# A change to a kernel

A Trainium2 kernel in raw Bass. Each change is traced through the code before it is run; then its result is given, and at the end why.

## The inputs

From the reference program:

~~~python
D_MODEL = 1024
BATCH = 1
SEQ = 1024
DEPTH = 1
DEC_BATCH = 1
DEC_SEQ = 32
PAST_LEN = 128
CHUNK = 64
HEAD_DIM = 64
CONV_DIM = 256
CONV_K = 3
FOX_HEADS = 8
FOX_DIM = FOX_HEADS * HEAD_DIM
MEM_HEADS = 4
MEM_DIM = MEM_HEADS * HEAD_DIM
N_MEM = 256
MIX_DIM = CONV_DIM + FOX_DIM + MEM_DIM
IN_COLS = 3 * CONV_DIM + 3 * FOX_DIM + FOX_HEADS + MEM_DIM
D_FF = 2816
Q_BLOCK = 128
EPS = 1e-6
F32 = jnp.float32
kernel_name = 'hybrid_streaming_conv_fox_memory_step'
_drawn_inputs = setup_inputs
def setup_inputs(seed: int = 0) -> dict:
    key = jax.random.key(seed)
    ks = jax.random.split(key, 32)
    def nrm(k, shape, scale=1.0):
        return jax.random.normal(k, shape, F32) * scale
    def gain(k, n):
        return 1.0 + 0.02 * jax.random.normal(k, (DEPTH, n), F32)
    return {
        'x_prompt': nrm(ks[0], (BATCH, SEQ, D_MODEL)),
        'x_sample': nrm(ks[1], (DEC_BATCH, DEC_SEQ, D_MODEL)),
        'cache_fox_k': nrm(ks[2], (DEPTH, DEC_BATCH, PAST_LEN, FOX_HEADS, HEAD_DIM)),
        'cache_fox_v': nrm(ks[3], (DEPTH, DEC_BATCH, PAST_LEN, FOX_HEADS, HEAD_DIM)),
        'cache_fox_logf': jax.nn.log_sigmoid(2.0 + nrm(ks[4], (DEPTH, DEC_BATCH, PAST_LEN, FOX_HEADS), 0.5)),
        'state_conv': nrm(ks[5], (DEPTH, DEC_BATCH, CONV_K - 1, CONV_DIM)),
        'cache_mem_k': nrm(ks[6], (DEPTH, DEC_BATCH, N_MEM, MEM_HEADS, HEAD_DIM)),
        'cache_mem_v': nrm(ks[7], (DEPTH, DEC_BATCH, N_MEM, MEM_HEADS, HEAD_DIM)),
        'mem_prompt': nrm(ks[8], (BATCH, N_MEM, D_MODEL)),
        'norm_ffn1': gain(ks[9], D_MODEL),
        'w_ffn1_gate': nrm(ks[10], (DEPTH, D_MODEL, D_FF), D_MODEL ** -0.5),
        'w_ffn1_up': nrm(ks[11], (DEPTH, D_MODEL, D_FF), D_MODEL ** -0.5),
        'w_ffn1_down': nrm(ks[12], (DEPTH, D_FF, D_MODEL), D_FF ** -0.5),
        'norm_mix': gain(ks[13], D_MODEL),
        'w_in': nrm(ks[14], (DEPTH, D_MODEL, IN_COLS), D_MODEL ** -0.5),
        'b_forget': 2.0 + nrm(ks[15], (DEPTH, FOX_HEADS), 0.5),
        'conv_w': nrm(ks[16], (DEPTH, CONV_K, CONV_DIM), CONV_K ** -0.5),
        'conv_b': nrm(ks[17], (DEPTH, CONV_DIM), 0.02),
        'q_norm_fox': gain(ks[18], HEAD_DIM),
        'k_norm_fox': gain(ks[19], HEAD_DIM),
        'q_norm_mem': gain(ks[20], HEAD_DIM),
        'k_norm_mem': gain(ks[21], HEAD_DIM),
        'norm_mem': gain(ks[22], D_MODEL),
        'w_mem_kv': nrm(ks[23], (DEPTH, D_MODEL, 2 * MEM_DIM), D_MODEL ** -0.5),
        'w_out': nrm(ks[24], (DEPTH, MIX_DIM, D_MODEL), MIX_DIM ** -0.5),
        'norm_ffn2': gain(ks[25], D_MODEL),
        'w_ffn2_gate': nrm(ks[26], (DEPTH, D_MODEL, D_FF), D_MODEL ** -0.5),
        'w_ffn2_up': nrm(ks[27], (DEPTH, D_MODEL, D_FF), D_MODEL ** -0.5),
        'w_ffn2_down': nrm(ks[28], (DEPTH, D_FF, D_MODEL), D_FF ** -0.5),
        'norm_final': gain(ks[29], D_MODEL),
    }
def setup_inputs(seed=0):
    import zlib
    import numpy as np
    out = dict(_drawn_inputs(seed))
    spreads = {}
    factors = {'cache_fox_logf': 33.176,
     'norm_ffn1': 4.687,
     'conv_b': 34.477,
     'q_norm_fox': 48.733,
     'k_norm_fox': 7.917,
     'q_norm_mem': 8.0,
     'k_norm_mem': 11.071,
     'norm_mem': 2.786,
     'norm_ffn2': 7.963,
     'norm_final': 8.569,
     'state_conv': 3.53}
    for name, (base, spread) in spreads.items():
        noise = np.random.default_rng([zlib.crc32(name.encode()), seed]).standard_normal(out[name].shape)
        drawn = base * np.exp(spread * noise) if base else spread * noise
        out[name] = __import__('jax').numpy.asarray(drawn.astype(out[name].dtype))
    for name, factor in factors.items():
        out[name] = (out[name] * factor).astype(out[name].dtype)
    return out
~~~

## The kernel

This version passes the check below. Parts that the changes do not touch are left out, as marked.

~~~python
import concourse.bass as bass
import concourse.mybir as mybir
from concourse.alu_op_type import AluOpType as ALU
from contextlib import ExitStack, nullcontext
F32 = mybir.dt.float32
F32R = mybir.dt.float32r
BF16 = mybir.dt.bfloat16
ACT = mybir.ActivationFunctionType
AX = mybir.AxisListType
P = 128
EPS = 1e-6
MASKED = -1e30
EXP_LN_SET = "natural_log_exp_and_others"
SILU_SET = "silu_and_others"
def hybrid_step(nc, i, o):
    D = i["x_prompt"].shape[2]
    SEQ = i["x_prompt"].shape[1]
    DEC = i["x_sample"].shape[1]
    PAST = i["cache_fox_k"].shape[2]
# ... lines 20 to 22 left out
    CONV = i["state_conv"].shape[3]
    FH = i["b_forget"].shape[1]
    FOX = FH * HD
    MEM = i["w_mem_kv"].shape[2] // 2
    T = SEQ + DEC
    KT = D // P
# ... lines 29 to 31 left out
    TILES = [(t * P, min(P, T - t * P)) for t in range((T + P - 1) // P)]
    NT = len(TILES)
    PT = SEQ // P
    NF = DFF // (2 * P)
    HALF, QC = T // 2, T // 4
    NI = 2 * NF
    KEYS = SEQ + PAST + DEC
# ... lines 39 to 44 left out
    with ctx:
        def sb(name, shape, dt=F32, scope=ctx):
            return scope.enter_context(nc.sbuf_tensor(name, shape, dt))
        def sem(name):
            return ctx.enter_context(nc.semaphore(name))
        PS = ctx.enter_context(nc.psum_tensor("banks", [P, 8 * 512], F32))
        def bank(b, n, rows=P):
            return PS[0:rows, 512 * b:512 * b + n]
        raw = sb("w_raw", [P, 4, KT * P])
        ps = ExitStack()
        sb("beside_memory", [P, 3, KT * P], F32, ps)
        memtok1 = sb("mem_by_token", [P, D], F32, ps)
# ... lines 57 to 59 left out
        whi = sb("w_hi", [P, 4, KT * P], F32R)
        wlo = sb("w_lo", [P, 4, KT * P], F32R)
        ident = sb("ident", [P, P])
# ... lines 63 to 80 left out
        HH, HL = (HH0, HH1), (HL0, HL1)
# ... lines 82 to 84 left out
        SS = sb("w_sums", [P, 4, 4 * P], F32, g1)
# ... lines 86 to 96 left out
        VO = sb("v_and_ones", [P, NT + 1, PAIR, P], F32, ax)
# ... lines 98 to 114 left out
        hh = sb("h_hi", [P, KT, T], F32R, ms_)
        hl = sb("h_lo", [P, KT, T], F32R, ms_)
# ... lines 117 to 135 left out
        pastl = sb("past_logf", [P, FH], F32, cs)
# ... lines 137 to 149 left out
        FL = sb("logf_rows", [FH, KEYS], F32, fs)
        FC = sb("F_rows", [FH, KEYS], F32, fs)
        FN = sb("minusF_rows", [FH, KEYS], F32, fs)
# ... lines 153 to 168 left out
        memtok = [raw[:, 3, :], memtok1[:, :]]
# ... lines 170 to 188 left out
        fg = semaphores("forget", "wloaded wsplit proj dve act past turned copied stored")
        W = semaphores("w_mixer", "loaded hi lo")
        CONVS = semaphores("conv", "proj stored state_loaded act dve")
        A = semaphores("att", "ck_loaded cv_loaded minusF_loaded proj squares sums rough nrm vcopied cturned past khi kdve "
                       "qhi qlo tturned tcopied scores smax mturned mcopied keyed expd pv rough_sum mixed stored")
        s_init = sem("attention_constants")
# ... lines 195 to 197 left out
        mp = semaphores("memprep", "loaded scaled act dve turned hi lo")
        fin = semaphores("final", "turned dve act gain stored_a stored_b stored_c")
        row_stored = (fin["stored_a"], fin["stored_b"], fin["stored_c"])
        ITER = {"conv": CONV // P, "fox": FOX // P, "mem": MEM // P}
# ... lines 202 to 212 left out
        def split3(eng, out, w_hi, w_lo, x_hi, x_lo, first, last, added=False):
# ... lines 214 to 219 left out
        PBANK = {"fox": [0, 1, 2, 3, 4, 5, 0, 1, 2], "mem": [0, 1, 2, 3, 4]}
# ... lines 221 to 252 left out
        def key_blocks(kind):
# ... lines 254 to 260 left out
            if kind == "fox":
                ends = [(SEQ, PAST, PT + 1, False), (SEQ + PAST, DEC, PT, True)]
            else:
                ends = [(NMEM + P * e, P, 2 + e, False) for e in range(2)]
            for x, at in enumerate(SAMPLE_AT[kind]):
                j, e = x % 2, x // 2
                kc, kr, vo, diag = ends[e]
                r.insert(n + at, (j, kc, kr, vo, SEQ, DEC, (7, 0)[j], 0, e == 0, e == 1, diag))
            return r
        BLOCKS = {k: key_blocks(k) for k in ("fox", "mem")}
        PARTS = {k: [(n, u[0], u[6], DEC if u[4] == SEQ else 512, 512 * (u[4] // 512))
                     for n, u in enumerate(BLOCKS[k]) if u[9]] for k in BLOCKS}
        HOOK = {"fox": [[t] for t in range(PT)], "mem": [[0, 1], [2, 3], [4, 5], [6, 7]]}
        TURN2 = {"fox": (9, 10), "mem": (3, 3)}
        SBANK = [2, 3, 6]
# ... lines 276 to 281 left out
        NTT = {k: len(TT[k]) for k in TT}
        NB = {k: len(BLOCKS[k]) for k in BLOCKS}
        NSTORED = {"fox": 96, "mem": 48}
        def upto(counts, g):
# ... lines 286 to 291 stand in the diff
        MBANK = 0
        POOL_SUMS = [(0, 1), (0, 1), (1,)]
        def sums_before(n, c):
            return 3 * sum(x < c for x in POOL_SUMS[n])
        TOK_BANK = [3, 4, 5, 7]
        OBANK = [0, 1, 2, 3, 4, 5, 6, 7]
        GSLOT = [0, 1, 2, 3, 4, 5, 6]
        USLOT = [7, 8, 9, 3, 4, 5, 6]
        CHAIN = [0, 1, 2, 0, 1, 2, 1]
# ... lines 301 to 311 left out
        def products(n):
            r = []
            for u in range(NU * n, NU * n + NU):
                zs = RUNS[u][2]
                for which in ("gate", "up"):
                    for x, z in enumerate(zs):
# ... lines 318 to 335 left out
        DBANK = [6, 7, 0, 1, 2, 3, 4, 5]
# ... lines 337 to 341 left out
        def _(sp):
            def load_x(c):
                for t in XG[c]:
                    s, n = TILES[t]
                    src = xp[s:s + n, :] if t < PT else xsm[:, :]
# ... lines 347 to 457 left out
            def load_mixer(v):
                kind, it = MIXER[v]
                src = {"conv": [(w_in, U0), (w_in, C0), (w_in, B0)], "fox": [(w_in, Q0), (w_in, K0), (w_in, V0)],
# ... lines 461 to 511 left out
            def store_tokens(g):
                kind, it = ATTEND[g]
                nt = PT if kind == "fox" else 2
                c = it * P
                last = NTT["fox"] // 2 if kind == "fox" else 1
                sp.wait_ge(A["tcopied"], upto(NTT, g) + last)
                dst = o[f"{kind}_k_prompt"][0, 0].rearrange("(t p) h d -> p t (h d)", p=P)
                sp.dma_start(dst[:, :, c:c + P], ktok[:, 0:nt, :]).then_inc(A["stored"], 16)
                if kind == "fox":
                    dst = o["fox_k_sample"][0, 0].rearrange("p h d -> p (h d)")
                    sp.dma_start(dst[:, c:c + P], ktok[0:DEC, PT, :]).then_inc(A["stored"], 16)
                sp.wait_ge(A["tcopied"], upto(NTT, g + 1))
                dst = o[f"{kind}_v_prompt"][0, 0].rearrange("(t p) h d -> p t (h d)", p=P)
                for j in range(PAIR):
                    sp.dma_start(dst[:, :, c + HD * j:c + HD * j + HD], VO[:, 0:nt, j, half_rows(j)])\
                      .then_inc(A["stored"], 16)
                    if kind == "fox":
                        sample = o["fox_v_sample"][0, 0].rearrange("p h d -> p (h d)")
                        sp.dma_start(sample[:, c + HD * j:c + HD * j + HD], VO[0:DEC, PT, j, half_rows(j)])\
                          .then_inc(A["stored"], 16)
            def load_w_out(b):
                sp.dma_start(raw[:, b % 4, :], w_out[b * P:(b + 1) * P, :]).then_inc(OUT[f"loaded{b % 4}"], 16)
# ... lines 534 to 541 stand in the diff
            sp.wait_ge(fg["dve"], 10)
            sp.dma_start(negF_rows, FN[:, :]).then_inc(fg["stored"], 16)
            sp.wait_ge(fg["stored"], 16)
            sp.wait_ge(fg["turned"], 1)
            load_minusF(0)
            sp.wait_ge(fg["copied"], 5)
            with nc.allow_non_contiguous_dma(reason="8 columns"):
# ... lines 549 to 554 stand in the diff
                    load_mixer(v + 1)
                else:
                    sp.wait_ge(W["lo"], 3 * len(MIXER))
                    for b in range(4):
# ... lines 559 to 566 left out
            sp.wait_ge(A["proj"], upto(NPROJ, NG))
            sp.wait_ge(MIX["stored"], 16 * (KT - 1))
            for b in range(3):
                sp.dma_start(mst[:, b, :], mix_rows[b]).then_inc(MIX[f"loaded{b}"], 16)
# ... lines 571 to 573 left out
            for b in range(3, 7):
                sp.wait_ge(MIX["lo"], b - 2)
                sp.dma_start(mst[:, b % 3, :], mix_rows[b]).then_inc(MIX[f"loaded{b % 3}"], 16)
# ... lines 577 to 591 left out
            sp.dma_start(raw[:, 3, :], i["norm_final"].broadcast_to((P, D))).then_inc(fin["gain"], 16)
            for t in range(NT):
# ... lines 594 to 596 left out
                sp.dma_start(dst, raw[0:n, t % 3, :]).then_inc(row_stored[t % 3], 16)
            for n, done in enumerate(row_stored):
                sp.wait_ge(done, 16 * len(range(n, NT, 3)))
            sp.wait_ge(CONVS["stored"], 32 * ITER["conv"])
            sp.wait_ge(fg["stored"], 48)
        @block.gpsimd
        def _(pool):
            pool.memset(ident[:, :], 0.0).then_inc(s_const, 1)
# ... lines 605 to 614 left out
            for m in (ident, identb):
# ... lines 616 to 619 left out
            def norm_sums(n, c):
# ... lines 621 to 623 left out
                for st, half in enumerate((4, 2)):
# ... lines 625 to 632 left out
            def ffn(n):
                f = FFN
                for g, (z, dh) in enumerate(GROUPS):
                    for p in range(NF):
                        e = 4 * NF * n + NF * g + p
                        pool.wait_ge(f["wd_hi"], e + 1)
                        pool.tensor_tensor(wlo[:, e % 4, :], raw[:, e % 4, :], whi[:, e % 4, :].bitcast(F32), ALU.subtract)\
                            .then_inc(f["wd_lo"], 1)
# ... lines 641 to 647 stand in the diff
                    w_lo(it, b)
            def split_in(v):
                if MIXER[v - 1][0] == "conv":
                    pool.wait_ge(CONVS["proj"], 9 * v)
                else:
                    pool.wait_ge(A["proj"], upto(NPROJ, v - ITER["conv"]))
# ... lines 654 to 660 stand in the diff
                norm_sums(1, c)
            pool.wait_ge(NORM[1]["lo"], 3 * KT)
            pool.memset(wfh[:, :, :].bitcast(F32), 0.0).then_inc(fg["wsplit"], 1)
            pool.memset(wfl[:, :, :].bitcast(F32), 0.0).then_inc(fg["wsplit"], 1)
# ... lines 665 to 668 left out
            pool.tensor_copy(wfh[:, :, 0:FH], wfr[:, :, :]).then_inc(fg["wsplit"], 1)
            pool.wait_ge(fg["wsplit"], 5)
            pool.tensor_tensor(wfl[:, :, 0:FH], wfr[:, :, :], wfh[:, :, 0:FH].bitcast(F32), ALU.subtract)\
# ... lines 672 to 674 left out
            pool.memset(KS2[:, :, :].bitcast(F32), 0.0).then_inc(s_init, 1)
            pool.memset(Q2[:, :, :].bitcast(F32), 0.0).then_inc(s_init, 1)
            for j in range(PAIR):
                pool.memset(VO[:, :, j, half_rows(1 - j)], 1.0).then_inc(s_init, 1)
            pool.wait_ge(s_init, 4)
            for j in range(PAIR):
                pool.memset(KS2[HD * (1 - j):HD * (1 - j) + 1, j, :].bitcast(F32), 1.0).then_inc(s_init, 1)
            pool.wait_ge(s_init, 6)
            split_in(ITER["conv"])
            pool.wait_ge(CONVS["stored"], 32 * ITER["conv"])
            pool.memset(mcol[:, :], 0.0).then_inc(s_init, 1)
            for v in range(ITER["conv"] + 1, len(MIXER)):
                if v == len(MIXER) - ITER["mem"] + 1:
                    for h in range(2):
                        pool.wait_ge(mp["hi"], h + 1)
                        ks = slice(4 * h, 4 * h + 4)
                        pool.tensor_tensor(meml[:, ks, :], memf[h], memh[:, ks, :].bitcast(F32), ALU.subtract)\
                            .then_inc(mp["lo"], 1)
                split_in(v)
            for b in range(KT):
                pool.wait_ge(OUT["hi"], b + 1)
# ... lines 696 to 700 left out
        def _(act):
            def x_copy(t):
                s, n = TILES[t]
                for h in range(2 if t in XG[2] else 1):
                    act.wait_ge(x0["turned"], 2 * t + h + 1)
                    act.activation(xT[:, 4 * h:4 * h + 4, s:s + n],
                                   bank(XBANK[t] + h, 512).rearrange("p (k n) -> p k n", k=4)[:, :, 0:n],
                                   ACT.Copy).then_inc(x0["copied_hi" if h else "copied_lo"], 1)
# ... lines 709 to 738 left out
            def part_hi(which, u, part):
# ... lines 740 to 743 left out
                if part in (1, 3):
                    act.wait_ge(f[f"{which}_sums"], 4 * u + (3 if part == 1 else 4))
                    src = SS[:, 0:2, :] if part == 1 else SS[:, 2:4, :]
                else:
                    act.wait_ge(f[f"{which}_loaded"], 32 * u + 32)
                    at = before + {0: 0, 2: 1, 4: 3}[part]
                    src = r[:, at:at + 1, :]
# ... lines 751 to 874 left out
            def x_ready(c):
                act.wait_ge(x0["copied_lo"], 5 if c < 2 else NT)
                act.wait_ge(x0["copied_hi"], 5 if c < 2 else NT)
            ffn(0, x_ready, lambda: None, lambda: None)
            nc.scalar.preload_act_table_set(EXP_LN_SET)
            def conv_hi(it, b):
# ... lines 881 to 889 stand in the diff
            def conv_step(it):
                L = CONVS
                for p, (s, w, sh, c) in enumerate(CPIECES):
                    col = s - CHUNKS[c][0] + 512 * cbank(it, 3 * c)
                    act.wait_ge(L["proj"], 9 * it + 3 * c + 1)
                    act.activation(cu[:, s:s + w], PS[:, col:col + w], ACT.Copy).then_inc(L["act"], 1)
# ... lines 896 to 903 stand in the diff
            def forget_log():
                act.wait_ge(fg["dve"], 4)
                act.activation(fe[:, :], fe[:, :], ACT.Exp, scale=-1.0).then_inc(fg["act"], 1)
                act.wait_ge(fg["act"], 1)
                act.activation(fe[:, :], fe[:, :], ACT.Ln, bias=onec[0:FH, 0:1]).then_inc(fg["act"], 1)
            def w_out_hi(b):
                act.wait_ge(OUT[f"loaded{b % 4}"], 16 * (b // 4) + 16)
                if b < 4:
                    act.wait_ge(A["proj"], upto(NPROJ, NG))
                    act.activation(whi[:, b, :], raw[:, b, :], ACT.Copy).then_inc(OUT["hi"], 1)
                else:
                    act.wait_ge(A["pv"], upto(NB, NG))
                    act.activation(woh[:, b - 4, :], raw[:, b - 4, :], ACT.Copy).then_inc(OUT["hi"], 1)
            def mix_hi(b):
                if b < KT - 1:
                    act.wait_ge(MIX[f"loaded{b % 3}"], 16 * (b // 3) + 16)
                    src = mst[:, b % 3, :]
                else:
                    act.wait_ge(A["mixed"], 18 * NG)
                    src = mixf[:, :]
                act.activation(hh[:, b, :], src, ACT.Copy).then_inc(MIX["hi"], 1)
            def attend(g):
                kind, it = ATTEND[g]
                proj0, sq0, nrm0, tt0, b0 = (upto(n, g) for n in (NPROJ, NSQ, NRM, NTT, NB))
                def head_rough(m):
# ... lines 929 to 931 left out
                    rough(A["rough"], 2 * n, bank(6 + m % 2, w), hr0[:, m % 2, 0:w])
                def past_keys():
# ... lines 934 to 936 left out
                    act.activation(kT[:, at:at + n], bank(0, n), ACT.Copy).then_inc(A["past"], 1)
                def k_hi():
                    act.wait_ge(A["past"], g + 1)
# ... lines 940 to 950 left out
                def tokens(q):
# ... lines 952 to 954 left out
                    src = bank(b, nt * P, n).rearrange("p (t n) -> p t n", t=nt)
                    if what == "k":
                        act.activation(ktok[0:n, t0:t0 + nt, :], src, ACT.Copy).then_inc(A["tcopied"], 1)
                        return
                    for j in range(PAIR):
                        mm = act.activation(VO[0:n, t0:t0 + nt, j, half_rows(j)], src[:, :, half_rows(j)], ACT.Copy)
                    mm.then_inc(A["tcopied"], 1)
                def maxima(x):
                    act.wait_ge(A["mturned"], 5 * g + x + 1)
                    if x == 0:
                        act.activation(Q2[HD:HD + 1, 0, SEQ:T], PS[HD:HD + 1, 512 * 2:512 * 2 + DEC], ACT.Copy,
                                       scale=-1.0)
                        act.activation(Q2[0:1, 1, SEQ:T], PS[0:1, 512 * 2 + DEC:512 * 2 + 2 * DEC], ACT.Copy,
# ... lines 968 to 971 left out
                    act.activation(Q2[r:r + 1, j, 512 * h:512 * h + 512], PS[r:r + 1, 512 * b:512 * b + 512], ACT.Copy,
                                   scale=-1.0).then_inc(A["mcopied"], 1)
                def exps(n):
# ... lines 975 to 979 left out
                    src = bank(SBANK[n % 3], w, kr)
                    if kind == "fox":
                        act.activation(dst, src, ACT.Exp, bias=Ftok[0:kr, vo, it * PAIR + j:it * PAIR + j + 1])\
                            .then_inc(A["expd"], 1)
                    else:
                        act.activation(dst, src, ACT.Exp).then_inc(A["expd"], 1)
                def sum_rough(x):
# ... lines 987 to 989 left out
                    act.wait_ge(A["mixed"], 18 * g + 3 * x)
                    at = 2 * (6 * g + x)
                    act.activation(lr[r, 0:w], bank(b, w)[r], ACT.Ln).then_inc(A["rough_sum"], 1)
# ... lines 993 to 999 stand in the diff
                    if what == "v":
                        act.activation(vT[:, s:s + w], bank(PBANK[kind][n], w), ACT.Copy).then_inc(A["vcopied"], 1)
                    else:
                        m = NORMED[kind].index(n)
                        if m >= 2:
                            act.wait_ge(A["sums"], sq0 + m - 1)
                        act.activation(hsq[:, m % 2, 0:w], bank(PBANK[kind][n], w), ACT.Square)\
# ... lines 1007 to 1014 stand in the diff
                        for h in range(2):
# ... lines 1016 to 1021 stand in the diff
                        act.wait_ge(A["stored"], upto(NSTORED, g))
                        tokens(0)
                    if kind == "fox" and n == 8:
# ... lines 1025 to 1037 left out
                if g == 0:
                    act.wait_ge(fg["copied"], 5)
# ... lines 1040 to 1055 left out
            for g in range(NG):
                if ATTEND[g] == ("mem", 0):
                    act.wait_ge(mp["loaded"], 32)
                    for t in range(2):
                        if t:
                            act.wait_ge(mp["act"], t)
                        act.activation(memsq[:, :], memtok[t], ACT.Square, accum_out=tiny[:, t:t + 1]).then_inc(mp["act"], 1)
                    act.wait_ge(mp["dve"], 1)
# ... lines 1064 to 1081 left out
        def _(dve):
# ... lines 1083 to 1349 left out
            def forget_sums():
                dve.wait_ge(fg["act"], 2)
                for a, b, n in ((0, 0, SEQ), (SEQ + PAST, SEQ, DEC)):
                    dve.scalar_tensor_tensor(FL[:, a:a + n], fz[:, b:b + n], 0.0, fe[:, b:b + n],
                                             ALU.min, ALU.subtract).then_inc(fg["dve"], 1)
                dve.wait_ge(fg["dve"], 7)
                for a, n in ((0, SEQ), (SEQ, PAST + DEC)):
                    dve.tensor_tensor_scan(FC[:, a:a + n], fone[:, 0:n], FL[:, a:a + n], 0.0, ALU.mult, ALU.add)\
                       .then_inc(fg["dve"], 1)
# ... lines 1359 to 1365 stand in the diff
                dve.tensor_copy(ltok[0:DEC, PT, :], PS[0:DEC, c0 + PT * FH:c0 + NT * FH]).then_inc(fg["copied"], 1)
                c0 += 80
                dve.tensor_copy(Ftok[:, 0:PT, :], PS[:, c0:c0 + PT * FH].rearrange("p (t h) -> p t h", h=FH))\
                   .then_inc(fg["copied"], 1)
                dve.tensor_copy(Ftok[0:DEC, PT, :], PS[0:DEC, c0 + PT * FH:c0 + NT * FH]).then_inc(fg["copied"], 1)
                dve.tensor_copy(Ftok[:, NT, :], PS[:, c0 + NT * FH:c0 + NT * FH + FH]).then_inc(fg["copied"], 1)
            def conv_step(it):
                L = CONVS
                for p, (s, w, sh, c) in enumerate(CPIECES):
                    base = 16 * it + 4 * p
                    def proj(which):
                        b = 512 * cbank(it, 3 * c + which) + s - CHUNKS[c][0]
                        return PS[:, b:b + w]
                    dve.wait_ge(L["proj"], 9 * it + 3 * c + 3)
# ... lines 1380 to 1387 left out
                    dve.tensor_tensor(cin[:, s + sh + 2:s + sh + 2 + w], cu[:, s:s + w], proj(1), ALU.mult)\
# ... lines 1389 to 1396 left out
                    dve.tensor_tensor(mixf[:, s:s + w], cacc[:, s:s + w], proj(2), ALU.mult).then_inc(L["dve"], 1)
            for it in range(ITER["conv"]):
                conv_step(it)
            for c, (s, w) in enumerate(CHUNKS):
                dve.wait_ge(fg["proj"], c + 1)
                dve.tensor_scalar(fz[:, s:s + w], bank(5 + c, w, FH), bfor[:, 0:1], None, ALU.add).then_inc(fg["dve"], 1)
# ... lines 1403 to 1409 stand in the diff
                    b = 512 * TOK_BANK[k // 2] + NMEM * (k % 2)
                    ins = dve.tensor_scalar(memf[k // 4][:, k % 4, :], PS[:, b:b + NMEM], gain[:, 3, k:k + 1], None,
                                            ALU.mult)
                    if k in (3, 7):
                        ins.then_inc(mp["dve"], 1)
            def mix_lo(b):
                src = mst[:, b % 3, :] if b < KT - 1 else mixf[:, :]
                dve.wait_ge(MIX["hi"], b + 1)
                dve.tensor_tensor(hl[:, b, :], src, hh[:, b, :].bitcast(F32), ALU.subtract).then_inc(MIX["lo"], 1)
            def attend(g):
# ... lines 1420 to 1424 left out
                def normed(m):
# ... lines 1426 to 1431 left out
                    rstd(A["nrm"], at, bank(6 + m % 2, w), hr0[:, m % 2, 0:w], hr[:, 0:w])
                    for what, c0, p0, pn in pieces(kind, n):
                        b = 512 * PBANK[kind][n] + p0
                        dve.scalar_tensor_tensor(dst[what][:, c0:c0 + pn], PS[:, b:b + pn], gains[what],
                                                 hr[:, p0:p0 + pn], ALU.mult, ALU.mult).then_inc(A["nrm"], 1)
                def k_twice():
                    dve.wait_ge(A["past"], g + 1)
# ... lines 1439 to 1442 left out
                def k_lo():
                    for j in range(PAIR):
                        dve.wait_ge(A["khi"], 2 * g + j + 1)
                        r = half_rows(j)
                        dve.tensor_tensor(KS2[r, j, 0:KEND[kind]], kT[r, 0:KEND[kind]],
                                          KS1[r, j, 0:KEND[kind]].bitcast(F32), ALU.subtract).then_inc(A["kdve"], 1)
                def q_lo(c):
                    s, w = CHUNKS[c]
                    for j in range(PAIR):
                        dve.wait_ge(A["qhi"], 12 * g + 4 * c + j + 1)
                        r = half_rows(j)
                        dve.tensor_tensor(Q1[half_rows(1 - j), j, s:s + w], qT[r, s:s + w],
                                          Q1[r, j, s:s + w].bitcast(F32), ALU.subtract).then_inc(A["qlo"], 1)
                def smax(n):
# ... lines 1457 to 1462 left out
                    if kind == "fox":
                        if 18 * g + n:
                            dve.wait_ge(A["smax"], 18 * g + n)
                        dve.tensor_tensor_reduce(junk[0:rows, 0:w], PS[0:rows, b:b + w], nF[0:rows, j, k0:k0 + w], 1.0,
                                                 -3e38, ALU.add, ALU.max, m).then_inc(A["smax"], 1)
                    else:
                        dve.reduce_max(m, PS[0:rows, b:b + w], axis=AX.X).then_inc(A["smax"], 1)
                def mixed(x):
# ... lines 1471 to 1475 left out
                    dve.tensor_tensor(lt[l, 0:w], PS[l, b:b + w], lr[l, 0:w], ALU.mult).then_inc(A["mixed"], 1)
                    dve.wait_ge(A["mixed"], at + 1)
                    dve.scalar_tensor_tensor(lt[r, 0:w], lt[l, 0:w], -2.0, lr[l, 0:w], ALU.add, ALU.mult)\
                       .then_inc(A["mixed"], 1)
                    dve.wait_ge(A["mixed"], at + 2)
                    if x == 0:
                        dve.wait_ge(MIX["stored"], 16 * (ITER["conv"] + g))
# ... lines 1483 to 1493 stand in the diff
                    if 1 <= m < 3:
                        q_lo(m - 1)
                    if m == 3:
                        q_lo(2)
# ... lines 1498 to 1504 stand in the diff
                    smax(n)
                for x in range(6):
                    mixed(x)
                    if g == NG - 1 and x < 4:
                        mix_lo(x)
            for g in range(NG):
                if ATTEND[g] == ("mem", 0):
                    dve.wait_ge(mp["act"], 2)
                    dve.tensor_scalar(tiny[:, 2:4], tiny[:, 0:2], 1.0 / D, None, ALU.mult).then_inc(mp["dve"], 1)
                    dve.wait_ge(mp["act"], 4)
                    rstd(mp["dve"], 1, tiny[:, 2:4], tiny[:, 14:16], tiny[:, 12:14])
                    for t in range(2):
                        dve.tensor_scalar(memtok[t], memtok[t], tiny[:, 12 + t:13 + t], None, ALU.mult)\
                           .then_inc(mp["scaled"], 1)
# ... lines 1519 to 1522 left out
            for m in range(3 * KT):
# ... lines 1524 to 1526 left out
                dve.tensor_tensor(xT[:, d, s:s + w], xT[:, d, s:s + w], bank(OBANK[d], w), ALU.add)\
# ... lines 1528 to 1530 left out
            for t in range(NT):
# ... lines 1532 to 1550 left out
        def _(pe):
            pe.wait_ge(s_const, 12)
            def x_turn(t):
# ... lines 1554 to 1559 left out
                for k in range(KT):
                    b = 512 * (XBANK[t] + k // 4) + P * (k % 4)
                    mm = pe.transpose(PS[:, b:b + n], x_tokens(t, n)[:, k * P:(k + 1) * P], ident[0:n, 0:n])
                    if k % 4 == 3:
                        mm.then_inc(x0["turned"], 1)
            def norm_mean(n, c):
                w = CHUNKS[c][1]
                if c not in POOL_SUMS[n]:
                    pe.wait_ge(NORM[n]["squares"], c + 1)
                    for k in range(KT):
                        mm = pe.matmul(bank(MBANK + c, w), onesD[:, :], nsq[:, k, 0:w], start=k == 0,
# ... lines 1571 to 1575 left out
            def product(b, block, x_hi, x_lo, s, w, fresh=None):
                for k in range(KT):
                    if fresh:
                        n, c = fresh
                        pe.wait_ge(NORM[n]["lo"], KT * c + k + 1)
                    ks = slice(k * P, (k + 1) * P)
                    mm = split3(pe, bank(b, w), whi[:, block, ks], wlo[:, block, ks], x_hi[:, k, s:s + w],
                                x_lo[:, k, s:s + w], k == 0, k == KT - 1)
                return mm
            def half_mean(n, c):
# ... lines 1586 to 1588 left out
                for k in range(KT):
                    mm = pe.matmul(bank(4 + c, QC), onesD[:, :], q[:, k, :], start=k == 0, stop=k == KT - 1)
# ... lines 1591 to 1595 left out
            def pair_product(n, which, u, s, z, b0, by_block):
# ... lines 1597 to 1612 left out
                def part(q, kk):
# ... lines 1614 to 1616 left out
                    mm = split3(pe, bank(b0 + CHAIN[q], QC), w_hi[:, 0, ks], w_lo[:, 0, ks], HH[z][:, q, kk, :],
# ... lines 1618 to 1630 left out
            def down_group(n, g):
                f = FFN
                z, dh = GROUPS[g]
                for p in range(NF):
# ... lines 1635 to 1639 left out
                    for j in range(2):
                        for x in range(8):
# ... lines 1642 to 1654 left out
                            mm = split3(pe, bank(DBANK[x], QC), whi[:, e % 4, ws], wlo[:, e % 4, ws],
                                        a[:, 0, j, QC * c:QC * c + QC], a[:, 1, j, QC * c:QC * c + QC], first, last)
                            if last and x < 7:
                                mm.then_inc(f["down_out"], 1)
                    mm.then_inc(f["down_done"], 1)
            def ffn(n):
                for w, (which, u, s, z, b0, first, last) in enumerate(PRODUCTS[n]):
# ... lines 1662 to 1672 left out
            pe.wait_ge(x0["copied_lo"], NT)
            pe.wait_ge(x0["copied_hi"], NT)
            ffn(0)
            def forget_gates():
                pe.wait_ge(fg["wsplit"], 6)
                for c, (s, w) in enumerate(CHUNKS):
                    consumed(ITER["conv"] - 1, c + 1)
                    for k in range(KT):
                        mm = split3(pe, bank(5 + c, w), wfh[:, k, :], wfl[:, k, :], hh[:, k, s:s + w],
# ... lines 1682 to 1689 stand in the diff
                if b == 0:
                    pe.wait_ge(CONVS["act"], 8 * it + 2 * p + 1)
                else:
                    pe.wait_ge(CONVS["dve"], 16 * it + 4 * p + (1 if b == 1 else 4))
            for it in range(ITER["conv"]):
                for c, (s, w) in enumerate(CHUNKS):
# ... lines 1696 to 1700 left out
                    for b in range(3):
                        if it == 0 and b == 1 and c == 0:
                            norm_mean(1, 1)
                        q = 3 * c + b
                        if c == 0:
                            pe.wait_ge(W["lo"], 3 * it + b + 1)
                        if it == 0 and q in (5, 6):
# ... lines 1708 to 1714 stand in the diff
                pe.wait_ge(mp["scaled"], 2)
                for k in range(KT):
                    for t in range(2):
                        b = 512 * TOK_BANK[k // 2] + NMEM * (k % 2) + t * P
                        mm = pe.transpose(PS[:, b:b + P], memtok[t][:, k * P:(k + 1) * P], ident[:, :])
                    if k % 2:
                        mm.then_inc(mp["turned"], 1)
            def attend(g):
                kind, it = ATTEND[g]
                proj0, sq0, nrm0, tt0, b0 = (upto(n, g) for n in (NPROJ, NSQ, NRM, NTT, NB))
                v = ITER["conv"] + g
# ... lines 1726 to 1731 stand in the diff
                    elif g and m == 1:
                        pe.wait_ge(A["mixed"], 18 * (g - 1) + 9)
                    pe.matmul(bank(6 + m % 2, w), onesH[:, :], hsq[:, m % 2, 0:w], start=True, stop=True)\
                      .then_inc(A["sums"], 1)
                def turn_past():
                    pe.wait_ge(A["ck_loaded"], 16 * g + 16)
                    pe.wait_ge(A["nrm"], nrm0 + nrm_count(kind, 0))
                    for t in range(1 if kind == "fox" else 2):
                        mm = pe.transpose(PS[:, t * P:t * P + P], ck[:, t, :], ident[:, :])
                    mm.then_inc(A["cturned"], 1)
                def bank_free(n):
                    b = PBANK[kind][n]
                    if b in PBANK[kind][:n]:
                        pe.wait_ge(A["nrm"], nrm0 + nrm_count(kind, PBANK[kind].index(b)))
                        if b == 0:
# ... lines 1747 to 1755 stand in the diff
                        pe.wait_ge(A["nrm"], nrm0 + NRM["mem"])
                        pe.wait_ge(A["vcopied"], upto(NV, g + 1))
                    elif what == "k":
                        pe.wait_ge(A["nrm"], nrm0 + NRM["fox"])
                    else:
                        pe.wait_ge(A["vcopied"], upto(NV, g) + (2 if t0 == 0 else 3))
                        if t0 == 8:
                            pe.wait_ge(A["tcopied"], tt0 + 1)
                            if g == 0:
                                pe.wait_ge(fg["copied"], 5)
                    for t in range(nt):
                        n = tile_rows(kind, t0 + t)
                        mm = pe.transpose(PS[0:n, 512 * b + t * P:512 * b + t * P + P], tok_source(kind, what, t0 + t),
                                          ident[:, :])
                    mm.then_inc(A["tturned"], 1)
                def scores(n):
# ... lines 1772 to 1775 left out
                    if n == 0:
# ... lines 1777 to 1781 left out
                        if g == 0:
                            pe.wait_ge(s_init, 7)
                    elif n == 1:
                        pe.wait_ge(A["tcopied"], tt0 + (3 if kind == "fox" else 2))
                    else:
                        pe.wait_ge(A["smax"], 18 * g + (n - 1 if n < 10 else n))
                    for c in range(0, w, 512):
                        cw = min(512, w - c)
                        diag = kind == "fox" and c + cw == w
                        mm = pe.matmul(PS[0:rows, base + c:base + c + cw], Q1[:, j, s:s + rows],
                                       KS1[:, j, k0 + c:k0 + c + cw], start=True, stop=not diag)
                        if diag:
                            mm = pe.matmul(PS[0:rows, base + w - rows:base + w], identb[0:rows, 0:rows],
                                           maskb[0:rows, 0:rows], start=False, stop=True)
                    mm.then_inc(A["scores"], 1)
# ... lines 1797 to 1804 left out
                def turn_four(j, h):
# ... lines 1806 to 1809 left out
                    elif h:
                        pe.wait_ge(A["tcopied"], tt0 + NTT[kind])
                    else:
                        pe.wait_ge(A["mcopied"], 5 * g + 1)
                    for t in range(4):
                        mm = turn_max(2 + PT * j + 4 * h + t, (2, 3, 7, 7)[2 * j + h], t * P)
                    mm.then_inc(A["mturned"], 1)
                def keyed(n):
# ... lines 1818 to 1821 left out
                    elif n == len(FULL[kind]):
# ... lines 1823 to 1826 left out
                    dst = PS[0:kr, at:at + w]
                    pe.matmul(dst, KS1[:, j, kc:kc + kr], Q1[:, j, q0:q0 + w], start=True, stop=False)
                    mm = pe.matmul(dst, KS2[:, j, kc:kc + kr], Q2[:, j, q0:q0 + w], start=False, stop=not diag)
                    if diag:
                        mm = pe.matmul(PS[0:kr, at:at + kr], maskb[0:kr, 0:kr], identb[0:kr, 0:kr], start=False, stop=True)
                    mm.then_inc(A["keyed"], 1)
                def weigh(n):
                    j, kc, kr, vo, q0, w, ob, oc, first, last, diag = BLOCKS[kind][n]
                    pe.wait_ge(A["expd"], b0 + n + 1)
                    if n == 0:
                        pe.wait_ge(A["tcopied"], tt0 + NTT[kind])
                    if q0 == SEQ and first:
# ... lines 1839 to 1841 left out
                    pe.matmul(PS[:, 512 * ob + oc:512 * ob + oc + w], VO[0:kr, vo, j, :], PRT[0:kr, (b0 + n) % 4, 0:w],
                              start=first, stop=last, skip_group_check=True).then_inc(A["pv"], 1)
                for n, (what, b, c) in enumerate(PROJ[kind]):
                    s, w = span(kind, n)
                    pe.wait_ge(W["lo"], 3 * v + b + 1)
                    bank_free(n)
                    xh, xl = x.get((kind, what), (hh, hl))
                    if (kind, it) == ("mem", 0) and n == 3:
# ... lines 1850 to 1860 stand in the diff
                    if kind == "fox" and n == 7:
                        turn_tokens(0)
# ... lines 1863 to 1877 stand in the diff
                scores(0)
                scores(1)
                if kind == "fox":
                    turn_tokens(3)
# ... lines 1882 to 1890 left out
                turn_max(1, 2, DEC).then_inc(A["mturned"], 1)
# ... lines 1892 to 1897 left out
                for n in range(NB[kind] + 2):
# ... lines 1899 to 1902 left out
                    if n < len(HOOK[kind]):
                        for t in HOOK[kind][n]:
                            scores(2 + PT + t)
# ... lines 1906 to 1910 left out
            for c, (s, w) in enumerate(CHUNKS):
                for ks in ((0, 1, 2, 3), (4, 5, 6), (7,)):
                    for d in range(KT):
# ... lines 1914 to 1917 left out
                        for k in ks:
# ... lines 1919 to 1923 left out
                            mm = split3(pe, bank(OBANK[d], w), h[:, k % 4, ds], l[:, k % 4, ds], hh[:, k, s:s + w],
# ... lines 1925 to 1932 left out
            for t in range(NT):
# ... lines 1934 to 1937 left out
                for k in range(KT):
                    b = 512 * (2 * (t % 2) + k // 4) + P * (k % 4)
                    mm = pe.transpose(PS[0:n, b:b + P], xT[:, k, s:s + n], ident[:, :])
# ... lines 1941 to 1968 left out
~~~

## The check

Each version is built for the chip and then run in the instruction-level simulator with its race detector on. The run must end, and the outputs must be finite and agree with the reference within bounds. A version can fail by a data race, a semaphore race, a deadlock, NaN or inf, wrong values, a read of memory that it has not written, or a refusal by the build. The simulator fills memory that was never written with NaN and refuses most reads of bytes that still belong to an earlier tile. The race detector takes semaphore waits and drains, with what follows from them, as order. Queue order serves between TensorE's matmuls and transposes, except in the row-tile case below; on another engine it does not order a compute instruction's write after an earlier compute instruction's read, whatever the distance. It also counts as data races, when nothing orders them, two engines on one PSUM bank and 32-partition quadrant, reads included; two matmuls from different row tiles of one tiling mode into one bank and quadrant; and two Pool instructions in which different Q7 cores both read or both write the same 16 partitions, the cores being counted from each operand's start partition. A wait on an engine's compute instruction covers its earlier compute instructions. Most reads of SBUF or PSUM bytes last written under another tensor's name are refused, padding included.

## Change 1, to the kernel above

~~~diff
--- before.py
+++ after.py
@@ -286,6 +286,8 @@
             return sum(counts[k] for k, _ in ATTEND[:g])
         def half_rows(j):
             return slice(HD * j, HD * j + HD)
+        def w_slot(v, b):
+            return (3 + b) % 4 if v == 1 else b
         CPIECES = [(0, 384, 0, 0), (384, 384, 0, 1), (768, SEQ - 768, 0, 2), (SEQ, DEC, 2, 2)]
         def cbank(it, q):
             return (3 + q + 9 * it) % 8
@@ -534,8 +536,6 @@
             mem_rows = i["mem_prompt"][0].rearrange("(t p) d -> p t d", p=P)
             sp.wait_ge(FFN["wd_lo"], 4 * NF)
             sp.wait_ge(FFN["down_done"], 4 * NF)
-            for t in range(2):
-                sp.dma_start(memtok[t], mem_rows[:, t, :]).then_inc(mp["loaded"], 16)
             sp.wait_ge(fg["proj"], 3)
             sp.wait_ge(s_xkeep, 16)
             load_cached(0)
@@ -549,6 +549,8 @@
                 sp.dma_start(o["fox_logf_prompt"][0, 0].rearrange("(t p) h -> p t h", p=P), ltok[:, 0:PT, :])\
                   .then_inc(fg["stored"], 16)
                 sp.dma_start(o["fox_logf_sample"][0, 0], ltok[0:DEC, PT, :]).then_inc(fg["stored"], 16)
+            for t in range(2):
+                sp.dma_start(memtok[t], mem_rows[:, t, :]).then_inc(mp["loaded"], 16)
             for g, (kind, it) in enumerate(ATTEND):
                 v = ITER["conv"] + g
                 if g + 1 < NG:
@@ -641,7 +643,8 @@
             ffn(0)
             def w_lo(v, b):
                 pool.wait_ge(W["hi"], 3 * v + b + 1)
-                pool.tensor_tensor(wlo[:, b, :], raw[:, b, :], whi[:, b, :].bitcast(F32), ALU.subtract)\
+                s = w_slot(v, b)
+                pool.tensor_tensor(wlo[:, s, :], raw[:, b, :], whi[:, s, :].bitcast(F32), ALU.subtract)\
                     .then_inc(W["lo"], 1)
             def conv_lo(it):
                 for b in range(3):
@@ -654,7 +657,7 @@
                     pool.wait_ge(A["kdve"], 4 * (v - ITER["conv"]))
                 pool.wait_ge(W["loaded"], 48 * v + 48)
                 for b in range(3):
-                    pool.tensor_copy(whi[:, b, :], raw[:, b, :]).then_inc(W["hi"], 1)
+                    pool.tensor_copy(whi[:, w_slot(v, b), :], raw[:, b, :]).then_inc(W["hi"], 1)
                     w_lo(v, b)
             conv_lo(0)
             for c in range(2):
@@ -881,9 +884,9 @@
                 act.wait_ge(W["loaded"], 48 * it + 48)
                 if it == 0:
                     act.wait_ge(FFN["down_done"], 4 * NF - 3 + b)
-                else:
-                    act.wait_ge(CONVS["proj"], 9 * it - 2 + b)
-                act.activation(whi[:, b, :], raw[:, b, :], ACT.Copy).then_inc(W["hi"], 1)
+                elif b:
+                    act.wait_ge(CONVS["proj"], 9 * it - 3 + b)
+                act.activation(whi[:, w_slot(it, b), :], raw[:, b, :], ACT.Copy).then_inc(W["hi"], 1)
             for b in range(3):
                 conv_hi(0, b)
             norm(1, lambda c: act.wait_ge(FFN["resid"], 32 if c else 16))
@@ -896,8 +899,8 @@
                     act.wait_ge(L["dve"], 16 * it + 4 * p + 1)
                     act.activation(cacc[:, s:s + w], cin[:, s + sh + 2:s + sh + 2 + w], ACT.Identity,
                                    bias=cvw[:, 3, it:it + 1], scale=cvw[:, 2, it:it + 1]).then_inc(L["act"], 1)
-                    if it + 1 < ITER["conv"] and p >= 2:
-                        for b in ((), (), (0,), (1, 2))[p]:
+                    if it + 1 < ITER["conv"]:
+                        for b in ((0,), (), (1,), (2,))[p]:
                             conv_hi(it + 1, b)
             for it in range(ITER["conv"]):
                 conv_step(it)
@@ -993,7 +996,7 @@
                     act.wait_ge(A["rough_sum"], at + 1)
                     act.activation(lr[r, 0:w], lr[r, 0:w], ACT.Exp, scale=-1.0).then_inc(A["rough_sum"], 1)
                 if g == 0:
-                    act.wait_ge(s_init, 7)
+                    forget_log()
                 for n, (what, _, c) in enumerate(PROJ[kind]):
                     s, w = span(kind, n)
                     act.wait_ge(A["proj"], proj0 + n + 1)
@@ -1007,8 +1010,6 @@
                             .then_inc(A["squares"], 1)
                     for m in SUMS_AFTER[kind].get(n, []):
                         head_rough(m)
-                    if g == 0 and n == 1:
-                        forget_log()
                     if n == (4 if kind == "fox" else 3):
                         past_keys()
                     if kind == "mem" and it == 0 and n == 1:
@@ -1016,6 +1017,8 @@
                             act.wait_ge(mp["dve"], 5 + h)
                             act.activation(memh[:, 4 * h:4 * h + 4, :], memf[h], ACT.Copy).then_inc(mp["hi"], 1)
                     if n in (2, 3, 4):
+                        if g == 0:
+                            act.wait_ge(s_init, 6)
                         q_hi(n - 2)
                     if kind == "fox" and n == 7:
                         k_hi()
@@ -1359,7 +1362,7 @@
                 dve.wait_ge(fg["dve"], 9)
                 dve.tensor_scalar(FN[:, :], FC[:, :], -1.0, None, ALU.mult).then_inc(fg["dve"], 1)
             def forget_by_token():
-                c0 = 512 * 3 + 320
+                c0 = 512 * 5 + 320
                 dve.wait_ge(fg["turned"], 2)
                 dve.tensor_copy(ltok[:, 0:PT, :], PS[:, c0:c0 + PT * FH].rearrange("p (t h) -> p t h", h=FH))\
                    .then_inc(fg["copied"], 1)
@@ -1403,7 +1406,7 @@
             dve.wait_ge(fg["dve"], 3)
             dve.scalar_tensor_tensor(fe[:, :], fz[:, :], -1.0, fz[:, :], ALU.mult, ALU.max).then_inc(fg["dve"], 1)
             dve.wait_ge(fg["past"], 1)
-            dve.tensor_copy(FL[:, SEQ:SEQ + PAST], bank(0, PAST, FH)).then_inc(fg["dve"], 1)
+            dve.tensor_copy(FL[:, SEQ:SEQ + PAST], bank(1, PAST, FH)).then_inc(fg["dve"], 1)
             def memory_gain():
                 for k in range(KT):
                     dve.wait_ge(mp["turned"], k // 2 + 1)
@@ -1483,11 +1486,12 @@
                     dve.scalar_tensor_tensor(mixf[r, s:s + w], PS[r, b:b + w], -1.0, lt[r, 0:w], ALU.mult, ALU.mult)\
                        .then_inc(A["mixed"], 1)
                 if g == 0:
-                    dve.wait_ge(s_init, 7)
+                    forget_sums()
                 for m in range(NSQ[kind]):
                     normed(m)
                     if g == 0 and m == 1:
-                        forget_sums()
+                        forget_by_token()
+                        dve.wait_ge(s_init, 6)
                     if kind == "mem" and it == 0 and m == 0:
                         dve.wait_ge(MIX["stored"], 16 * (ITER["conv"] + g))
                         memory_gain()
@@ -1498,7 +1502,7 @@
                 k_twice()
                 k_lo()
                 if g == 0:
-                    forget_by_token()
+                    dve.wait_ge(s_init, 7)
                 if kind == "fox":
                     dve.wait_ge(A["minusF_loaded"], 32 * g + 32)
                 for n in range(18):
@@ -1682,8 +1686,8 @@
                                     hl[:, k, s:s + w], k == 0, k == KT - 1)
                     mm.then_inc(fg["proj"], 1)
                 pe.wait_ge(fg["wloaded"], 32)
-                consumed(ITER["conv"] - 1, 4)
-                pe.transpose(bank(0, PAST, FH), pastl[:, :], ident[:, :]).then_inc(fg["past"], 1)
+                consumed(ITER["conv"] - 1, 5)
+                pe.transpose(bank(1, PAST, FH), pastl[:, :], ident[:, :]).then_inc(fg["past"], 1)
             def consumed(it, q):
                 c, b = divmod(q, 3)
                 p = (0, 1, 3)[c]
@@ -1708,7 +1712,7 @@
                             pe.wait_ge(NORM[1]["dve"], 11 * (0, 2)[q - 5] + 3)
                         if 9 * it + q >= 8:
                             consumed(*divmod(9 * it + q - 8, 9))
-                        product(cbank(it, q), b, hh, hl, s, w, (1, c) if it == 0 and b == 0 else None)\
+                        product(cbank(it, q), w_slot(it, b), hh, hl, s, w, (1, c) if it == 0 and b == 0 else None)\
                             .then_inc(CONVS["proj"], 1)
             forget_gates()
             def turn_memory():
@@ -1726,6 +1730,8 @@
                 x = {("mem", "k"): (memh, meml), ("mem", "v"): (memh, meml)}
                 def head_sums(m):
                     w = span(kind, NORMED[kind][m])[1]
+                    if g == 0 and m < 2:
+                        pe.wait_ge(fg["dve"], 2 + m)
                     pe.wait_ge(A["squares"], sq0 + m + 1)
                     if m >= 2:
                         pe.wait_ge(A["nrm"], nrm0 + nrm_count(kind, m - 2))
@@ -1747,9 +1753,20 @@
                             pe.wait_ge(A["past"], g + 1)
                     elif g and b in (0, 1, 4, 5):
                         pe.wait_ge(A["mixed"], 18 * (g - 1) + {0: 12, 1: 6, 4: 15, 5: 18}[b])
-                    elif g == 0 and n == 0:
-                        pe.wait_ge(fg["dve"], 5)
-                        pe.wait_ge(CONVS["dve"], 16 * ITER["conv"])
+                    elif g == 0 and n < 5:
+                        consumed(ITER["conv"] - 1, 4 + n)
+                        if n == 1:
+                            pe.wait_ge(fg["dve"], 5)
+                    elif g == 0 and n == 5:
+                        pe.wait_ge(fg["copied"], 5)
+                def turn_forget():
+                    pe.wait_ge(fg["dve"], 10)
+                    for n, (src, at) in enumerate(((FL, 320), (FN, 400))):
+                        for t in range(NT + n):
+                            c0, w = (t * P, P) if t < PT else ((SEQ + PAST, DEC), (SEQ, PAST))[t - PT]
+                            b = 512 * 5 + at + t * FH
+                            mm = pe.transpose(PS[0:w, b:b + FH], src[:, c0:c0 + w], ident[0:FH, 0:FH])
+                        mm.then_inc(fg["turned"], 1)
                 def turn_tokens(q):
                     what, t0, nt, b = TT[kind][q]
                     if kind == "mem":
@@ -1850,11 +1867,13 @@
                         pe.wait_ge(mp["lo"], 2)
                     if (kind, it) == ("mem", 0) and n in (2, 3):
                         pe.wait_ge(mp["dve"], 6)
-                    product(PBANK[kind][n], b, xh, xl, s, w).then_inc(A["proj"], 1)
+                    product(PBANK[kind][n], w_slot(v, b), xh, xl, s, w).then_inc(A["proj"], 1)
                     for m in SUMS_AFTER[kind].get(n, []):
                         head_sums(m)
                     if n == (4 if kind == "fox" else 3):
                         turn_past()
+                    if g == 0 and n == 1:
+                        turn_forget()
                     if (kind, it) == ("mem", 0) and n == 1:
                         pe.wait_ge(A["mixed"], 18 * g)
                         turn_memory()
@@ -1863,15 +1882,6 @@
                 if kind == "fox":
                     turn_tokens(1)
                     turn_tokens(2)
-                    if g == 0:
-                        pe.wait_ge(fg["dve"], 10)
-                        pe.wait_ge(A["tcopied"], 1)
-                        for n, (src, at) in enumerate(((FL, 320), (FN, 400))):
-                            for t in range(NT + n):
-                                c0, w = (t * P, P) if t < PT else ((SEQ + PAST, DEC), (SEQ, PAST))[t - PT]
-                                b = 512 * 3 + at + t * FH
-                                mm = pe.transpose(PS[0:w, b:b + FH], src[:, c0:c0 + w], ident[0:FH, 0:FH])
-                            mm.then_inc(fg["turned"], 1)
                 else:
                     turn_tokens(0)
                     turn_tokens(1)
~~~

### Trace

1. Inventory, in diff order.
   - `w_slot(v, b)` is new: v == 1 gives whi/wlo slots 3, 0, 1, and any other v gives 0, 1, 2. The raw slots stay 0, 1, 2.
   - SP: the load of `memtok` (raw slot 3 and `memtok1`) moves below the waits on `fg["dve"]`, `fg["turned"]` and `fg["copied"]`.
   - Pool: `w_lo` and `split_in` address slots through `w_slot`.
   - ACT: `conv_hi` gets new waits and a new slot, and runs at pieces 0, 2, 3.
   - ACT: `s_init >= 7` at the start of attend(0) becomes `forget_log()`, and `s_init >= 6` is added at n = 2, 3, 4.
   - DVE: the turned forget rows are read from bank 5, and the past row from bank 1.
   - DVE: `forget_sums` moves first, `forget_by_token` moves after normed(1), and `s_init` is split into 6 and 7.
   - PE: the past transpose goes to bank 1, products use `w_slot`, `head_sums` and `bank_free` get new waits, and `turn_forget` runs after n = 1 in bank 5.

2. Slot 3 at v = 1, b = 0. `conv_hi(1, 0)` now has no wait on PE of its own. Who last reads whi[3]? It is the down product with e = 4*NF-1. ACT reaches this call inside piece 0 of `conv_step(0)`, after `act.wait_ge(L["proj"], 9 * it + 3 * c + 1)`, which is proj >= 1. PE increments that after all of its down matmuls. The Trainium skill's TensorE page says matmuls start and complete in program order, so the slot's readers are done. Pool's read of whi[3] preceded a `wd_lo` that PE's down work consumed. Pool writes wlo[3] after W hi >= 4, which carries the same order.

3. b = 1 goes to slot 0. Its readers at v = 0 are q = 0, 3, 6, and the last increment is proj 7. The wait is 9 - 3 + 1 = 7. b = 2 goes to slot 1, with readers q = 1, 4, 7 and last proj 8; the wait is 9 - 3 + 2 = 8. Both match. Pool's earlier reads of slots 0 and 1 are covered because PE waited for W lo 1 and 2 before those products.

4. Can the earlier `conv_hi(1, 0)` hang? It needs W loaded >= 96, from `load_mixer(1)`. That call's place is among the left-out SP lines. The raw blocks it overwrites need only W lo of v = 0, from Pool's `conv_lo(0)`, which ran already. The printed lines show no cycle. PE's q = 8 needs only `consumed(0, 0)`, CONVS act >= 1, which ACT gives before `conv_hi(1, 0)`.

5. v = 2. `split_in(2)` waits CONVS proj >= 18, so all v = 1 reads of slots 3, 0, 1 are over before slots 0, 1, 2 are written. PE reads through `w_slot(2, b) = b`, which agrees. Later, `w_out_hi(3)` writes whi[3] after all mixer projections.

6. `memtok1` is allocated in stack `ps` after a 12 KiB filler placed directly behind raw. If `ps` closes in the left-out lines, `memtok1` covers exactly whi slot 3. Does the load collide with v = 1? SP now issues it after `sp.wait_ge(fg["copied"], 5)`. DVE's copies follow `fg["turned"]` 2, which PE increments after all 18 conv products. The last reader of whi[3] is therefore finished, and so is Pool's w_lo(1, 0), which PE waited for. Nothing writes slot 3 through `w_slot` afterwards. The first user waits `mp["loaded"]` 32 at the first mem iteration. The overlap would be ordered.

7. Forget and past banks. cbank(1, q) = (12 + q) % 8, so q = 0..8 give 4, 5, 6, 7, 0, 1, 2, 3, 4. The past transpose in bank 1 waits `consumed(1, 5)`: c = 1, b = 2, p = 1, hence CONVS dve >= 16 + 4 + 4 = 24, the mixf product that read proj(2) of piece 1. The bank is right. DVE reads `bank(1, PAST, FH)` after `fg["past"]`.

8. `bank_free` at g = 0, n = 0..4, targets banks 0, 1, 2, 3, 4 and waits consumed(1, 4..8).
   - q = 4 is bank 0: dve 16 + 4 + 1 = 21.
   - q = 5 is bank 1, plus fg dve >= 5 for the past copy.
   - q = 6 is bank 2: act 8 + 6 + 1 = 15.
   - q = 7 is bank 3: dve 29.
   - q = 8 is bank 4: dve 32.

   All agree with each bank's last reader. Piece 3 stands for chunk 2, and piece 2 comes before it on the same engine.

9. Banks 6 and 7 held forget projections c = 1, 2. The old fg dve >= 5 at n = 0 is gone; do the head sums race with the fz reads? m = 0 waits fg dve >= 2 (bank 6), and m = 1 waits >= 3 (bank 7). The new pair of waits covers it.

10. Bank 5. The fz read is fg dve 1, and `turn_forget` waits 10. FL turns fill columns 320 to 391 (9 × 8) and FN turns 400 to 479 (10 × 8), inside 512. DVE reads at 512 * 5 + 320 after turned >= 2. Product n = 5 writes bank 5 only after copied >= 5. No reader is uncovered.

11. Counts and cycles. DVE has given fg dve 5 before attend. ACT's `forget_log` needs 4 and gives act 2. `forget_sums` needs act 2 and gives 6 to 10. PE turns after n = 1 on 10. DVE then does normed(0) and normed(1) before copying, while PE stalls at n = 5 for the copies. Are head sums 0 and 1 issued before n = 5? `SUMS_AFTER` is left out. ACT's `q_hi` runs at n = 2, 3, 4 for chunks 0 to 2, which fits early sums. Nothing printed shows a cycle.

12. The moved `s_init` waits. The seven increments are KS2, Q2, two VO halves, two KS2 ones rows, and mcol, which comes after CONVS stored >= 64. ACT's q_hi and its VO writes follow s_init >= 6. DVE's q_lo, k_twice and k_lo follow its own wait for 6, and smax follows 7.

13. What did the old 7 also cover? It held ACT and DVE back until the conv state stores had finished. hsq, vT, qT, hr, FC, FN, ltok and Ftok may now be written earlier. DVE's own conv reads are closed for ACT by fg dve >= 4. A pending DMA read of a conv buffer would matter only if one of these tensors shares its bytes, and most of those allocations are left out. KS2, Q2 and VO were already written before that wait, and so was FL's past part. mcol keeps its wait. The overlap is possible but not shown.

14. `fone`, read by the scan, might have relied on the dropped wait. If Pool fills it near the wfh work, DVE is ordered through `fg["proj"]`, which PE gives after wsplit >= 6. That writer is not printed.

15. Weighing. No fault follows from the printed lines. The riskiest new access is `conv_hi(1, 0)` writing whi slot 3 without its own release wait, and `act.wait_ge(L["proj"], 9 * it + 3 * c + 1)` closes it. What remains is a data race through a hidden overlap with conv buffers whose stores are pending, and, less likely, a cycle through hidden placement. The forecast is a pass.

Verdict before the run: it passes the check (chance of passing: 70 in 100).

### Result

The version passed the check. It also gave the right result on a Trainium2 chip.

## Why change 1 passed

A near version failed with a data race:

~~~text
RaceCondition: Single-core race (core 0)
WRITE(mem_by_token) without proper synchronization with prior op READ(w_hi) which is Pool instruction #89, but this WRITE is only synchronized with Pool instructions through #79. The current op is SDMA packets on HWDGE queue of SP (qSPDynamicHW) engines 0,1,2,3,4,5,6,7,8,9,10,11,12,13,14,15 (#218 on engine 0).
Prior Instruction I-1170 :  PL TensorTensor wait:S[w_mixer_hi]>=8 out=[dt.float32r@w_lo_set+3072:[[4096, 128], [1, 1024]]] in=[dt.float32@w_raw_set+1024:[[4096, 128], [1, 1024]], dt.float32@w_hi_set+3072:[[4096, 128], [1, 1024]]] op=AluOpType.subtract  update:S[w_mixer_lo]++1
[cut]
~~~

From that version to this one:

~~~diff
--- before.py
+++ after.py
@@ -288,5 +288,5 @@
             return slice(HD * j, HD * j + HD)
         def w_slot(v, b):
-            return (3 * v + b) % 4
+            return (3 + b) % 4 if v == 1 else b
         CPIECES = [(0, 384, 0, 0), (384, 384, 0, 1), (768, SEQ - 768, 0, 2), (SEQ, DEC, 2, 2)]
         def cbank(it, q):
@@ -537,6 +537,4 @@
             sp.wait_ge(FFN["wd_lo"], 4 * NF)
             sp.wait_ge(FFN["down_done"], 4 * NF)
-            for t in range(2):
-                sp.dma_start(memtok[t], mem_rows[:, t, :]).then_inc(mp["loaded"], 16)
             sp.wait_ge(fg["proj"], 3)
             sp.wait_ge(s_xkeep, 16)
@@ -552,4 +550,6 @@
                   .then_inc(fg["stored"], 16)
                 sp.dma_start(o["fox_logf_sample"][0, 0], ltok[0:DEC, PT, :]).then_inc(fg["stored"], 16)
+            for t in range(2):
+                sp.dma_start(memtok[t], mem_rows[:, t, :]).then_inc(mp["loaded"], 16)
             for g, (kind, it) in enumerate(ATTEND):
                 v = ITER["conv"] + g
~~~

The easiest break is slot 3 of `whi`. The filler `[P, 3, KT * P]` puts `memtok1` on exactly those bytes, as the message shows: a write of `mem_by_token` against a read of `w_hi` at +3072.

The near version used `(3 * v + b) % 4`. Its blamed Pool instruction waits `w_mixer_hi` >= 8 = 3*2 + 1 + 1, so it is `w_lo(2, 1)`, in slot 7 % 4 = 3. The memory load stood before `sp.wait_ge(fg["proj"], 3)`, behind FFN waits, and carried no order after that read.

Here `return (3 + b) % 4 if v == 1 else b` leaves v = 1, b = 0 as the only mixer use of slot 3. The load follows `sp.wait_ge(fg["copied"], 5)`. Those DVE copies follow `fg["turned"]` 2. PE raises that after all 18 conv products, and it had waited W lo >= 4 before reading slot 3. That orders the load after ACT's write, Pool's read and PE's reads. Later mixer steps use slots 0 to 2, so the tokens survive until the first mem step.

The deciding rule, that a write needs semaphore order after another engine's earlier read, comes from the check and the message. That TensorE matmuls complete in program order is from the Trainium skill's TensorE page.

The trace in hindsight. The forecast was right. Step 6 decided it: it derived the `memtok1` overlap with slot 3 and closed it through `fg["copied"]` 5. The near version's message confirms that overlap, which the step held as conditional. Step 15 named `conv_hi(1, 0)` as riskiest; the near run points to the memory load instead. Steps 4, 11, 13 and 14 rested on left-out lines: SP's `load_mixer(1)` placement, `SUMS_AFTER`, the conv buffers' placement and the writer of `fone`. The pass settles these for the simulator: no deadlock and no race was reported. The right result on the chip is an observation of its own. Either hunk of the near diff alone is not run.

To carry over. When weight slots are rotated into a slot whose bytes a closed scope's tensor also names, list every iteration that lands there, and check that the aliasing load waits for the last reader and that no later iteration writes the slot before the loaded data is used.
